# A change to a kernel

A Trainium2 kernel in Tile. Each change is traced through the code before it is run; then its result is given, and at the end why.

## The inputs

From the reference program:

~~~python
D_MODEL = 1024
BATCH = 1
SEQ = 512
DEPTH = 2
HEAD_DIM = 64
PLE_DIM = 256
GRID_W = 64
ROPE_THETA = 10000.0
RMS_EPS = 1e-6
D_FF = 2816
A_HEADS = 12
A_KV_HEADS = 4
A_GROUP = A_HEADS // A_KV_HEADS
A_RADIUS = 128
B_PAIRS = ((128, 1), (512, 4), (2048, 16))
B_SLOTS = 4
B_HEADS = B_SLOTS * len(B_PAIRS)
C_HEADS = D_MODEL // HEAD_DIM
NA_KH = 8
NA_KW = 16
A_Q = A_HEADS * HEAD_DIM
A_KV = A_KV_HEADS * HEAD_DIM
B_W = B_HEADS * HEAD_DIM
AB_IN = A_Q + 2 * A_KV + 3 * B_W
AB_OUT = A_Q + B_SLOTS * HEAD_DIM
C_IN = 3 * C_HEADS * HEAD_DIM
C_OUT = C_HEADS * HEAD_DIM
N_EVEN = (DEPTH + 1) // 2
N_ODD = DEPTH // 2
NEG_INF = -1e30
kernel_name = 'hybrid_banded_dilated_neighbourhood_encoder'
_drawn_inputs = setup_inputs
def setup_inputs(seed: int = 0) -> dict:
    key = jax.random.key(seed)
    ks = jax.random.split(key, 21)
    d = D_MODEL
    def nrm(k, shape, scale):
        return scale * jax.random.normal(k, shape, jnp.float32)
    def gain(k, shape):
        return 1.0 + 0.05 * jax.random.normal(k, shape, jnp.float32)
    return {
        'x': nrm(ks[0], (BATCH, SEQ, d), 1.0),
        'p': nrm(ks[1], (DEPTH, BATCH, SEQ, PLE_DIM), 1.0),
        'norm_ffn1': gain(ks[2], (DEPTH, d)),
        'ffn1_w_gate': nrm(ks[3], (DEPTH, d, D_FF), d ** -0.5),
        'ffn1_w_up': nrm(ks[4], (DEPTH, d, D_FF), d ** -0.5),
        'ffn1_w_down': nrm(ks[5], (DEPTH, D_FF, d), D_FF ** -0.5),
        'norm_mix': gain(ks[6], (DEPTH, d)),
        'w_in_ab': nrm(ks[7], (N_EVEN, d, AB_IN), d ** -0.5),
        'sink_a': nrm(ks[8], (N_EVEN, A_HEADS), 0.5),
        'w_out_ab': nrm(ks[9], (N_EVEN, AB_OUT, d), AB_OUT ** -0.5),
        'w_in_c': nrm(ks[10], (N_ODD, d, C_IN), d ** -0.5),
        'rpb_c': nrm(ks[11], (N_ODD, C_HEADS, 2 * NA_KH - 1, 2 * NA_KW - 1), 0.5),
        'w_out_c': nrm(ks[12], (N_ODD, C_OUT, d), C_OUT ** -0.5),
        'norm_ffn2': gain(ks[13], (DEPTH, d)),
        'ffn2_w_gate': nrm(ks[14], (DEPTH, d, D_FF), d ** -0.5),
        'ffn2_w_up': nrm(ks[15], (DEPTH, d, D_FF), d ** -0.5),
        'ffn2_w_down': nrm(ks[16], (DEPTH, D_FF, d), D_FF ** -0.5),
        'norm_ple': gain(ks[17], (DEPTH, d)),
        'w_ple_gate': nrm(ks[18], (DEPTH, d, d), d ** -0.5),
        'w_ple_proj': nrm(ks[19], (DEPTH, PLE_DIM, d), PLE_DIM ** -0.5),
        'norm_final': gain(ks[20], (d,)),
    }
def setup_inputs(seed=0):
    import zlib
    import numpy as np
    out = dict(_drawn_inputs(seed))
    spreads = {}
    factors = {'norm_mix': 4.055, 'sink_a': 8.0, 'norm_ple': 4.932}
    for name, (base, spread) in spreads.items():
        noise = np.random.default_rng([zlib.crc32(name.encode()), seed]).standard_normal(out[name].shape)
        drawn = base * np.exp(spread * noise) if base else spread * noise
        out[name] = __import__('jax').numpy.asarray(drawn.astype(out[name].dtype))
    for name, factor in factors.items():
        out[name] = (out[name] * factor).astype(out[name].dtype)
    return out
~~~

## The kernel

This version passes the check below. Parts that the changes do not touch are left out, as marked.

~~~python
from contextlib import ExitStack
import numpy as np
import concourse.bass as bass
import concourse.tile as tile
from concourse import mybir
from concourse._compat import with_exitstack
F32 = mybir.dt.float32
F32R = mybir.dt.float32r
BF16 = mybir.dt.bfloat16
AF = mybir.ActivationFunctionType
ALU = mybir.AluOpType
P = 128
T = 512
D = 1024
KC = D // P
DFF = 2816
NF = DFF // P
DEPTH = 2
HD = 64
GRID_W = 64
NA_KH, NA_KW = 8, 16
EPS = 1e-6
NEG = -1e30
NB = T // P
UNIT = 8 * P
N_NORM = 4 * DEPTH + 1
OPEN = 2
PART = .8
WARM = 12
FRONT = 4
FAST = range(5, NF)
SUMS = 0, 1, 2, 3
UP_AT = 3
LEAD = 6
ACTS = 62
TMPS = 8
WR = 5
RPB_W = 48
class Trunk:
    def __init__(self, ctx, tc, io):
        self.tc, self.nc, self.io = tc, tc.nc, io
        pool = lambda name, bufs, **kw: ctx.enter_context(tc.tile_pool(name=name, bufs=bufs, **kw))
        psum = bass.MemoryType.PSUM
        self.cp = pool("const", 1)
        self.sp = pool("small", 2)
        self.ap_ = pool("act", ACTS)
        self.tp = pool("tmp", TMPS)
        self.wr = pool("wraw", WR)
        self.wh = pool("whi", 4)
        self.wl = pool("wlo", 4)
        self.ps = pool("psmm", 3, space=psum)
        self.px = pool("pss", 2, space=psum)
        self.pt = pool("pst", 2, space=psum)
        self.po = pool("pso", 1, space=psum)
        self.dp = pool("dram", 1, space=bass.MemoryType.DRAM)
        self.n = 0
        self.ahead = []
        self.pinned = False
        self.open = {}
    def nm(self, s):
        self.n += 1
        return f"{s}_{self.n}"
    def tmp(self, dt=F32, shape=(P, T)):
        return self.tp.tile(list(shape), dt, tag="tmp", name=self.nm("tmp"))
    def act(self, dt=F32, shape=(P, T)):
        return self.ap_.tile(list(shape), dt, tag="act", name=self.nm("act"))
    def small(self, tag, shape, dt=F32, bufs=2):
        return self.sp.tile(list(shape), dt, tag=tag, name=self.nm(tag), bufs=bufs)
    def bank(self, pool=None, tag="mm"):
        pool = pool or self.ps
        return pool.tile([P, T], F32, tag=tag, name=self.nm(tag))
    def sbank(self):
        return self.bank(self.px, "sc")
    def tbank(self):
        return self.bank(self.pt, "tr")
    def obank(self):
        return self.bank(self.po, "ob")
    def setup(self):
        nc, io = self.nc, self.io
        self.gain = self.cp.tile([P, N_NORM, KC], F32, name="gain")
        nc.scalar.dma_start(self.gain, io["gain"])
        self.ident = self.cp.tile([P, P], F32, name="ident")
        self.ones = self.cp.tile([P, P], F32, name="ones")
        nc.vector.memset(self.ones, 1.0)
        self.mhalf = self.cp.tile([P, 8], F32, name="mhalf")
# ... lines 86 to 91 left out
        for _ in range(WARM):
            nc.tensor.matmul(bank, idle[:, 0:P], idle, start=True, stop=True)
        self.h, units = [], []
        w = io["gu1"][0, 0]
        q = UNIT // 4
        pieces = {0: ((0, 0, q), (0, q, 2 * q)), 1: ((0, 2 * q, UNIT),), UP_AT: ((1, 2 * q, UNIT), (1, 0, 2 * q))}
        self.begin_norm(0)
        self.pinned = True
        for n in range(KC + LEAD):
            if n < KC:
                self.h.append(self.act())
                nc.sync.dma_start(self.h[n], io["xT"][:, n, :])
            if n in (0, UP_AT):
                units.append(self.unit_tiles())
                nc.sync.dma_start(units[-1][0], w[:, :UNIT] if n else w[:, UNIT:])
            c = n - LEAD
            if c >= 0:
                last = self.norm_split(c)
                for j, a, b in pieces.get(c, ()):
                    self.split(*(y[:, a:b] for y in units[j]))
        self.pinned = False
        self.last = last
        self.ahead = [u[1:] for u in units]
        nc.sync.dma_start(self.ident, io["ident"])
    def put(self, ins):
        return self.tc.keep_in_program_order(ins) if self.pinned else ins
    def split(self, src, hi, lo, lo_eng=None):
        self.put(self.nc.scalar.activation(hi, src, AF.Copy))
        self.put((lo_eng or self.nc.vector).tensor_tensor(lo, src, hi.bitcast(F32), op=ALU.subtract))
    def lo_eng(self):
        self.turn = (self.turn + 1) % 3
        return self.nc.vector if self.turn else self.nc.gpsimd
    def unit_tiles(self):
        return (self.wr.tile([P, UNIT], F32, tag="wr", name=self.nm("wr")),
                self.wh.tile([P, UNIT], F32R, tag="wh", name=self.nm("wh")),
                self.wl.tile([P, UNIT], F32R, tag="wl", name=self.nm("wl")))
    def unit(self, src, cols=UNIT, lo_eng=None):
        nc = self.nc
        raw, hi, lo = self.unit_tiles()
        nc.sync.dma_start(raw[:, :cols], src)
        self.split(raw[:, :cols], hi[:, :cols], lo[:, :cols], lo_eng)
        return hi, lo
    def mm3(self, out, stat, mov, start, stop):
        mm = self.nc.tensor.matmul
        mm(out, stat[0], mov[0], start=start, stop=False)
        mm(out, stat[0], mov[1], start=False, stop=False)
        mm(out, stat[1], mov[0], start=False, stop=stop)
    def mm_unit(self, out, u, xs, start, stop):
        for i, x in enumerate(xs):
            w = (u[0][:, i * P:(i + 1) * P], u[1][:, i * P:(i + 1) * P])
            self.mm3(out, w, x, start and i == 0, stop and i == len(xs) - 1)
    def begin_norm(self, k):
        self.k = k
        self.xg = [None] * KC
        self.acc = self.rt = self.rc = None
    def norm_chunk(self, c):
        self.norm_split(c)
        self.norm_square(c)
    def norm_split(self, c):
        nc = self.nc
        h, g = self.h[c], self.gain[:, self.k, c:c + 1]
        if self.k < N_NORM - 1:
            hi, lo = self.act(F32R), self.act(F32R)
            ins = (self.put(nc.scalar.activation(hi, h, AF.Copy, scale=g)),
                   self.put(nc.vector.scalar_tensor_tensor(lo, h, g, hi.bitcast(F32), op0=ALU.mult, op1=ALU.subtract)))
            self.xg[c] = (hi, lo)
            return ins
    def norm_square(self, c):
        nc = self.nc
        sq = self.tmp() if c else self.small("ssq", [P, T], bufs=1)
        ins = nc.scalar.activation(sq, self.h[c], AF.Square)
        if self.k == 0:
            self.tc.keep_in_program_order(ins)
        if c == 0:
            self.acc = sq
        else:
            eng = nc.vector if c == KC - 1 or self.k == 0 else nc.gpsimd
            eng.tensor_tensor(self.acc, self.acc, sq, op=ALU.add)
    def stat(self, tag, cols):
        nc, n = self.nc, len(cols)
        ps = self.tbank()
        for i, x in enumerate(cols):
            nc.tensor.matmul(ps[:, i:i + 1], self.acc[:, x], self.ones[:, 0:1], start=True, stop=True)
        ms, r = self.small("ms", [P, NB]), self.small(tag, [P, NB])
        nc.vector.tensor_scalar(ms[:, :n], ps[:, :n], 1.0 / D, EPS, op0=ALU.mult, op1=ALU.add)
        nc.gpsimd.tensor_tensor(r[:, :n], ms[:, :n], self.mhalf[:, :n], op=ALU.pow)
        return r
    @property
    def rcol(self):
        if self.rc is None:
            self.rc = self.stat("rcol", [slice(i * P, (i + 1) * P) for i in range(NB)])
        return self.rc
    def spread(self, rcol):
        n = rcol.shape[-1]
        rp = self.tbank()[:, :n * P]
        for b in range(n):
            self.nc.tensor.transpose(rp[:, b * P:(b + 1) * P], rcol[:, b:b + 1].broadcast_to([P, P]), self.ident)
        return rp
    @property
    def R(self):
        if self.rt is None:
            self.rt = self.small("R", [P, T], bufs=1)
            self.nc.scalar.activation(self.rt, self.spread(self.rcol), AF.Copy)
        return self.rt
    def pair_front(self, w, m, first, ahead):
        nc = self.nc
        pgu = [self.bank(), self.sbank()]
        for j in range(2):
            u = self.ahead.pop(0) if self.ahead else self.unit(w[:, (1 - j) * UNIT:(2 - j) * UNIT])
            if not (first and m == 0):
                self.mm_pair(pgu[j], u, self.xg, j)
            elif j == 0:
                gate = u
            else:
                for k in range(KC):
                    self.mm_pair(pgu[0], gate, self.xg, 0, (k,))
                    if k >= UP_AT:
                        self.mm_pair(pgu[1], u, self.xg, 1, (k - UP_AT,))
                self.mm_pair(pgu[1], u, self.xg, 1, range(KC - UP_AT, KC))
            if j == 0 and m == 0 and not first:
                self.rcol
        if m == 0 and first:
            with ExitStack() as s:
                for ins in self.last:
                    s.enter_context(self.tc.issue_after(ins.ins))
                self.ahead = [self.unit(ahead[:, (1 - j) * UNIT:(2 - j) * UNIT]) for j in range(2)]
            for c in range(KC):
                self.norm_square(c)
        R = self.R
        t1, t2 = self.tmp(), self.tmp()
        nc.vector.tensor_tensor(t1, pgu[0], R, op=ALU.mult)
        nc.scalar.activation(t1, t1, AF.Silu)
        nc.vector.tensor_tensor(t2, pgu[1], R, op=ALU.mult)
        nc.vector.tensor_tensor(t2, t1, t2, op=ALU.mult)
        return t2
    def mm_pair(self, p, u, xs, j, ks=range(KC)):
        for k in ks:
            c = (k + KC // 2 * j) % KC * P
            self.mm3(p, (u[0][:, c:c + P], u[1][:, c:c + P]), xs[k], k == 0, k == KC - 1)
    def pair(self, w, y):
        nc = self.nc
        pgu = []
        for j in range(2):
            u = self.unit(w[:, (1 - j) * UNIT:(2 - j) * UNIT])
            p = self.sbank() if j else self.bank()
            self.mm_pair(p, u, y, j)
            pgu.append(p)
        t = self.tmp()
        nc.scalar.activation(t, pgu[0], AF.Silu)
        nc.vector.tensor_tensor(t, pgu[1], t, op=ALU.mult)
        return t
    def halves(self, c):
        nc, H = self.nc, T // 2
        v, out = [], []
        for k in (c, c + KC // 2):
            x = self.tmp()
            nc.vector.scalar_tensor_tensor(x, self.h[k], self.gain[:, self.k, k:k + 1], self.R, op0=ALU.mult, op1=ALU.mult)
            out.append(self.split_chunk(x, nc.vector))
            v += [x[:, :H], x[:, H:]]
        b11, b12, b21, b22 = v
        s, r = self.tmp(), self.tmp()
        t1, t2, t3, t4 = s[:, :H], s[:, H:], r[:, :H], r[:, H:]
        tt = nc.vector.tensor_tensor
        stt = nc.vector.scalar_tensor_tensor
        tt(t1, b11, b12, op=ALU.subtract)
        stt(t2, t1, -1.0, b22, op0=ALU.mult, op1=ALU.subtract)
        tt(t3, b22, b12, op=ALU.subtract)
        stt(t4, t2, -1.0, b21, op0=ALU.mult, op1=ALU.subtract)
        return (*out, [self.split_chunk(x, nc.vector) for x in (s, r)])
    def pair_fast(self, w, y, t):
        nc, H = self.nc, T // 2
        half, M = KC // 2, UNIT // 2
        ra, rs = [self.wr.tile([P, UNIT], F32, tag="wr", name=self.nm("wr")) for _ in range(2)]
        rb = self.tp.tile([P, T], F32, tag="rb", name=self.nm("rb"), bufs=2)
        dma = nc.sync.dma_start
        dma(rb, w[:, :M])
        dma(rs, w[:, M:M + UNIT])
        nc.gpsimd.dma_start(rs, w[:, :UNIT], accum_op=ALU.add)
        dma(ra, w[:, UNIT:])
        def parts(raw, n=UNIT):
            hi = self.wh.tile([P, UNIT], F32R, tag="wh", name=self.nm("wh"))
            lo = self.wl.tile([P, UNIT], F32R, tag="wl", name=self.nm("wl"))
            self.split(raw, hi[:, :n], lo[:, :n])
            return hi, lo
        tt = nc.vector.tensor_tensor
# ... lines 277 to 279 left out
        wr = parts(ra)
        l, r = slice(0, H), slice(H, T)
        ab, ed, cb = self.bank(), self.sbank(), self.obank()
        pa, pb, pc, pe, pd = ab[:, l], ab[:, r], cb[:, l], ed[:, l], ed[:, r]
        def product(out, w, off, xs, x, start, stop):
            for k in range(half):
                c = slice(off + k * P, off + (k + 1) * P)
                mm = nc.tensor.matmul
                mm(out, w[0][:, c], xs[k][0][:, x], start=start and k == 0, stop=False, skip_group_check=True)
                mm(out, w[0][:, c], xs[k][1][:, x], start=False, stop=False, skip_group_check=True)
                mm(out, w[1][:, c], xs[k][0][:, x], start=False, stop=stop and k == half - 1, skip_group_check=True)
        t12, t34 = [[t[k][j] for k in range(half)] for j in range(2)]
        gt, up, xy = self.tmp(), self.tmp(), self.tmp()
        product(pa, wa, 0, y[:half], l, True, False)
        product(pb, wa, M, y[half:], l, False, False)
        with self.tc.high_priority():
            copy = nc.scalar.activation(gt[:, l], pb, AF.Copy)
            tt(gt[:, l], pa, gt[:, l], op=ALU.add)
        with self.tc.issue_after(copy.ins):
            wb = parts(rb, M)
        product(pc, ws, M, t34, l, True, True)
        product(pd, ws, 0, t12, l, True, False)
        product(pa, wr, 0, t12, r, False, False)
        with self.tc.high_priority():
            nc.scalar.activation(xy[:, l], pa, AF.Copy)
        product(pe, wb, 0, t34, r, False, True)
        product(pa, wr, M, y[half:], r, False, True)
        tt(xy[:, r], pc, xy[:, l], op=ALU.add)
        two = lambda x: x.rearrange("p (a x) -> p a x", a=2)
        tt(two(up), two(ed), xy[:, r].unsqueeze(1).broadcast_to([P, 2, H]), op=ALU.add)
        nc.scalar.activation(gt[:, r], pa, AF.Copy)
        tt(gt[:, r], pd, gt[:, r], op=ALU.add)
        nc.scalar.activation(gt, gt, AF.Silu)
        nc.vector.scalar_tensor_tensor(gt, up, -1.0, gt, op0=ALU.mult, op1=ALU.mult)
        return gt
    def ffn(self, i, which, k_next):
        nc, io = self.nc, self.io
        gu, dn = io[f"gu{which}"], io[f"dn{which}"]
        first = i == 0 and which == 1
        a, y, t = [], [None] * KC, [None] * (KC // 2)
        if first:
            kept = io["xT"].rearrange("p c t -> c p t")
        else:
            kept = self.dp.tile([KC, P, T], F32, name=f"kept_{i}_{which}")
            for c in range(KC):
                nc.sync.dma_start(kept[c], self.h[c])
        for m in range(NF):
            if m < FRONT:
                r = self.pair_front(gu[i, m], m, first, gu[i, m + 1])
            elif m in FAST:
                r = self.pair_fast(gu[i, m], y, t)
            else:
                r = self.pair(gu[i, m], y)
            ah, al = self.act(F32R), self.act(F32R)
            self.split(r, ah, al)
            a.append((ah, al))
            for c, after in enumerate(SUMS):
                if m == after:
                    y[c], y[c + KC // 2], t[c] = self.halves(c)
        self.begin_norm(k_next)
        for m in range(KC):
            for c in range(m + 1 if m else 0, min(m + 2, KC)):
                self.h[c] = self.act()
                nc.sync.dma_start(self.h[c], kept[c])
            p = self.sbank() if m % 2 else self.bank()
            for s in range(0, NF, 8):
                e = min(NF, s + 8)
                u = self.unit(dn[i, m, :, s * P:e * P], (e - s) * P)
                self.mm_unit(p, u, a[s:e], s == 0, e == NF)
            h = self.h[m]
            nc.vector.scalar_tensor_tensor(h, p, 0.5, h, op0=ALU.mult, op1=ALU.add)
            self.norm_chunk(m)
    def project(self, src):
        u = self.unit(src, lo_eng=self.lo_eng())
        p = self.bank()
        self.mm_unit(p, u, self.xg, True, True)
        return p
    def stack_q(self, q):
        nc = self.nc
        out = []
        for hf in range(2):
            own, oth = slice(hf * HD, (hf + 1) * HD), slice((1 - hf) * HD, (2 - hf) * HD)
            t = self.act(F32R)
            nc.scalar.activation(t[own, :], q[own, :], AF.Copy)
            nc.vector.tensor_tensor(t[oth, :], q[own, :], t[own, :].bitcast(F32), op=ALU.subtract)
            out.append(t)
        return out
    def stack_k(self, k, low):
        nc = self.nc
        out = []
        for hf in range(2):
            own, oth = slice(hf * HD, (hf + 1) * HD), slice((1 - hf) * HD, (2 - hf) * HD)
            t = self.act(F32R)
            nc.scalar.activation(t[own, :], k[own, :], AF.Copy)
            nc.sync.dma_start(t[oth, :].bitcast(F32), t[own, :].bitcast(F32))
            nc.gpsimd.tensor_tensor(low[hf][own, :], k[own, :], t[own, :].bitcast(F32), op=ALU.subtract)
            out.append(t)
        return out
    def lows(self):
        out = []
        for hf in range(2):
            t = self.act(F32R)
            self.nc.gpsimd.memset(t[(1 - hf) * HD:(2 - hf) * HD, :].bitcast(F32), 0.0)
            out.append(t)
        return out
    def residues(self, v):
        out = []
        for r in range(4):
            if r % 2 == 0:
                two = self.act()
            t = two[:, r % 2 * 256:(r % 2 + 1) * 256]
            for b in range(NB):
                self.nc.sync.dma_start(t[b * 32:(b + 1) * 32, :], v[b][r::4, :])
            out.append(t)
        return out
    def project_v(self, src, view, rcol, parts=True):
        nc = self.nc
        banks = [self.bank(), self.bank()]
        ps = [banks[b // 2][:, b % 2 * 256:(b % 2 + 1) * 256] for b in range(NB)]
        for q in range(2):
            u = self.unit(src[:, q * UNIT:(q + 1) * UNIT], lo_eng=self.lo_eng())
            for kk in range(4):
                k = 4 * q + kk
                h, l = (x[:, kk * 256:(kk + 1) * 256] for x in u)
                for b in range(NB):
                    xh, xl = (view(x, b) for x in self.xg[k])
                    first, last = k == 0 and b % 2 == 0, k == KC - 1 and b % 2 == 1
                    nc.tensor.matmul(ps[b], xh, h, start=first, stop=False, skip_group_check=True)
                    nc.tensor.matmul(ps[b], xh, l, start=False, stop=False, skip_group_check=True)
                    nc.tensor.matmul(ps[b], xl, h, start=False, stop=last, skip_group_check=True)
        out = []
        for b in range(NB):
            r = rcol[:, b:b + 1]
            with self.tc.high_priority():
                if not parts:
                    v = self.act()[:, :256]
                    nc.scalar.activation(v, ps[b], AF.Copy, scale=r)
                else:
                    t = self.act(F32R)
                    v = t.rearrange("p (h x) -> p h x", h=4)
                    p = ps[b].rearrange("p (h x) -> p h x", h=4)
                    nc.scalar.activation(v[:, :, 0:HD], p, AF.Copy, scale=r)
                    nc.vector.scalar_tensor_tensor(v[:, :, HD:], p, r, v[:, :, 0:HD].bitcast(F32),
                                                   op0=ALU.mult, op1=ALU.subtract)
                    v = t
            out.append(v)
        return out
    def transposed(self, blocks):
        nc = self.nc
        n = len(blocks) * P
        t = self.tbank()
        for i, b in enumerate(blocks):
            nc.tensor.transpose(t[:, i * P:(i + 1) * P], b, self.ident)
        hi, lo = self.tmp(F32R), self.tmp(F32R)
        with self.tc.high_priority():
            self.split(t[:, :n], hi[:, :n], lo[:, :n])
        return hi[:, :n], lo[:, :n]
    def pv(self, out, v, p, start, stop):
        mm = self.nc.tensor.matmul
        mm(out, v, p[0], start=start, stop=False, skip_group_check=True)
        mm(out, v, p[1], start=False, stop=stop, skip_group_check=True)
    def windows_pv(self, o, es, vcol):
        for x in range(NB):
            qb = range(*self.window(x))
            blocks = []
            for b in qb:
                off = (x - self.window(b)[0]) * P
                blocks.append(es[b][:, off:off + P])
            hi, lo = self.transposed(blocks)
            self.pv(o[:, qb[0] * P:(qb[-1] + 1) * P], vcol(x), (hi, lo), x == 0, x == NB - 1)
    def out_part(self, w, m, mix, cs):
        if m not in self.open:
            self.open[m] = self.unit(w[m]), self.bank() if m < OPEN or m % 2 else self.sbank()
        u, p = self.open[m]
        for c in cs:
            ww = (u[0][:, c * P:(c + 1) * P], u[1][:, c * P:(c + 1) * P])
            self.mm3(p, ww, mix[c], c == 0, c == KC - 1)
        return p
    def out_proj(self, w, mix, done, k_next):
        nc = self.nc
        self.begin_norm(k_next)
        for m in range(KC):
            p = self.out_part(w, m, mix, range(done if m < OPEN else 0, KC))
            del self.open[m]
            nc.vector.tensor_tensor(self.h[m], p, self.h[m], op=ALU.add)
            self.norm_chunk(m)
    def rope(self, p, kind):
        nc = self.nc
        if self.cosr is None:
            self.cosr, self.sinr = self.act(), self.act()
            nc.vector.tensor_tensor(self.cosr, self.rot[0], self.R, op=ALU.mult)
            nc.vector.tensor_tensor(self.sinr, self.rot[1], self.R, op=ALU.mult)
        o, u = self.act(), self.tmp()
        if kind == "n":
            v = w = lambda x: x
        elif kind == "r":
            v, w = (lambda x: x.rearrange("p (r a) -> p a r", r=4)), (lambda x: x.rearrange("p (a r) -> p a r", r=4))
        else:
            v, w = (lambda x: x.rearrange("p (b r a) -> p b a r", b=NB, r=4)), (lambda x: x.rearrange("p (b a r) -> p b a r", b=NB, r=4))
        with self.tc.high_priority():
            nc.vector.tensor_tensor(v(u), w(p), w(self.sinr), op=ALU.mult)
            nc.vector.tensor_tensor(v(o), w(p), w(self.cosr), op=ALU.mult)
        for i in range(4):
            j = i ^ 1
            nc.gpsimd.dma_start(o[i * 32:(i + 1) * 32, :], u[j * 32:(j + 1) * 32, :], accum_op=ALU.add)
        return o
    def scores(self, q, k, hf, b, m):
        nc = self.nc
        lo, hi = self.window(b)
        n, off = (hi - lo) * P, (lo - b + 1) * P
        mask, st = m
        s = self.sbank()
        e = self.act()[:, :n]
        qq, kk = slice(b * P, (b + 1) * P), slice(lo * P, hi * P)
        for i in range(2):
            nc.tensor.matmul(s[:, :n], q[hf][:, qq], k[i][hf][:, kk], start=i == 0, stop=i == 1)
        nc.vector.tensor_tensor_reduce(e, s[:, :n], mask[:, off:off + n], op0=ALU.add, op1=ALU.max, scale=0.125,
                                       scalar=-3e38, accum_out=st)
        return e
    @staticmethod
    def window(b):
        return max(b - 1, 0), min(b + 2, NB)
    def ab(self, k_next):
        nc, io = self.nc, self.io
        cos, sin = self.act(), self.act()
        nc.sync.dma_start(cos, io["cos"])
        nc.sync.dma_start(sin, io["sin"])
        self.rot, self.cosr = (cos, sin), None
        m_a, m_b0, m_br = self.act(), self.act(), self.act()
        nc.sync.dma_start(m_a[:, :384], io["mask_a"])
        nc.sync.dma_start(m_b0[:, :384], io["mask_b0"])
        nc.sync.dma_start(m_br[:, :256], io["mask_br"])
        sink = self.small("sink", [P, 12])
        nc.sync.dma_start(sink, io["sink"].partition_broadcast(P))
        self.turn = 1
        mix = [None] * KC
        w = io["qk_ab"]
        nat = lambda x, b: x[:, b * P:(b + 1) * P]
        v = {}
        t = {}
        def proj(key, i, kind):
            return key, 1, lambda: t.__setitem__(key, self.rope(self.project(w[i]), kind))
        def proj_a(gp):
            def k_step():
                k, low = self.rope(self.project(w[12 + 4 * gp]), "n"), self.lows()
                t["ak", gp] = (self.stack_k(k, low), low)
            def q_step(j):
                t["aq", gp, j] = self.stack_q(self.rope(self.project(w[13 + 4 * gp + j]), "n"))
            return [(("ak", gp), 1, k_step)] + [(("aq", gp, j), 1, lambda j=j: q_step(j)) for j in range(3)]
        def proj_b(sp):
            def q_step():
                t["bq", sp, 0] = self.stack_q(self.rope(self.project(w[6 * sp]), "b"))
            def k_step():
                k, low = self.rope(self.project(w[6 * sp + 1]), "n"), self.lows()
                t["bk", sp, 0] = (self.stack_k(k, low), low)
            steps = [(("bk", sp, 0), 1, k_step), (("bq", sp, 0), 1, q_step)]
            for g in (1, 2):
                steps.append(proj(("bq", sp, g), 6 * sp + 2 * g, "r"))
                steps.append(proj(("bk", sp, g), 6 * sp + 2 * g + 1, "r"))
            return steps
        def proj_v(key, i):
            if i < 2:
                f = lambda: v.__setitem__(key, self.project_v(io["v_ab"][i], nat, self.rcol))
            else:
                f = lambda: v.__setitem__(key, self.residues(
                    self.project_v(io["v_ab"][i], nat, self.rcol, parts=False)))
            return [(key, 2.4, f)]
        a0, a1 = proj_a(0), proj_a(1)
        fill = (a0[:2] + proj_v("va", 0) + a0[2:] + a1 + proj_b(0) + proj_v("vb", 1) + proj_v(("vr", 0), 2)
                + proj_b(1) + proj_v(("vr", 1), 3))
        steps = (self.a_steps(0, t, v, m_a, sink, mix) + self.a_steps(1, t, v, m_a, sink, mix)
                 + self.b_steps(0, t, v, m_b0, m_br, mix) + self.b_steps(1, t, v, m_b0, m_br, mix))
        fill += [(("o", m), PART, lambda m=m: self.out_part(io["o_ab"], m, mix, range(6))) for m in range(OPEN)]
        self.weave(steps, fill, after={("o", 0): 26})
        self.out_proj(io["o_ab"], mix, 6, k_next)
    @staticmethod
    def weave(steps, fill, lead=1, after=()):
        by, after = {}, dict(after)
        for i, (needs, _, _) in enumerate(steps):
            for k in needs:
                by.setdefault(k, i)
        end = len(steps) + lead
        for i in range(len(fill) - 1, 0, -1):
            name, prev = fill[i][0], fill[i - 1][0]
            by[prev] = min(by.get(prev, end), by.get(name, end))
        total, work = sum(f[1] for f in fill), sum(s[1] for s in steps)
        n, done, past = 0, 0, 0
        for i, (_, weight, f) in enumerate(steps):
            while n < len(fill) and after.get(fill[n][0], 0) <= i and (
                    by.get(fill[n][0], end) <= i + lead or (done + fill[n][1]) * work <= past * total):
                done += fill[n][1]
                fill[n][2]()
                n += 1
            f()
            past += weight
        for _, _, f in fill[n:]:
            f()
    def split_chunk(self, raw, lo_eng=None):
        hi, lo = self.act(F32R), self.act(F32R)
        self.split(raw, hi, lo, lo_eng or self.nc.gpsimd)
        return hi, lo
    def a_steps(self, gp, t, v, m_a, sink, mix):
        heads = [(hf, j) for j in range(3) for hf in range(2)]
        es, raw = {}, {}
        def soft(hf, j):
            h = 6 * gp + 3 * hf + j
            es[hf, j] = self.a_soft(t["aq", gp, j], t["ak", gp], hf, sink[:, h:h + 1], m_a)
        def pv(hf, j):
            if hf == 0:
                raw[j] = self.act()
            g = 2 * gp + hf
            o = self.obank()
            self.windows_pv(o, es[hf, j], lambda x: v["va"][x][:, g * P:(g + 1) * P])
            self.half_sum(o, slice(hf * HD, (hf + 1) * HD), raw[j])
            if hf:
                mix[3 * gp + j] = self.split_chunk(raw[j])
        steps = []
        for i in range(len(heads) + 1):
            if i < len(heads):
                steps.append(([("ak", gp), ("aq", gp, heads[i][1])], 1, lambda h=heads[i]: soft(*h)))
            if i:
                steps.append((["va"], 1, lambda h=heads[i - 1]: pv(*h)))
        return steps
    def a_soft(self, q, k, hf, s, m_a):
        nc = self.nc
        st = self.small("st_a", [P, 5, NB])
        mx, neg, den, snk, rd = (st[:, i, :] for i in range(5))
        es = [self.scores(q, k, hf, b, (m_a, mx[:, b:b + 1])) for b in range(NB)]
        nc.vector.tensor_scalar(neg, mx, s, -1.0, op0=ALU.max, op1=ALU.mult)
        nc.vector.tensor_scalar(snk, neg, s, None, op0=ALU.add)
        nc.scalar.activation(snk, snk, AF.Exp)
        for b in range(NB):
# ... lines 612 to 616 left out
        return es
    def b_steps(self, sp, t, v, m_b0, m_br, mix):
        nc = self.nc
        c = {}
        def soft(hf):
# ... lines 622 to 628 left out
            for r in range(0, 4, 2):
                s = self.sbank()
                e = self.act()
                for i in range(2):
                    rr = slice((r + i) * P, (r + i + 1) * P)
                    for g in (1, 2):
                        nc.tensor.matmul(s[:, (2 * i + g - 1) * P:(2 * i + g) * P], t["bq", sp, g][rows, rr],
                                         t["bk", sp, g][rows, rr], start=True, stop=True)
                for i in range(2):
                    x = slice(2 * i * P, 2 * (i + 1) * P)
# ... lines 639 to 646 left out
        def merge():
# ... lines 648 to 655 left out
            nc.vector.tensor_tensor(zs, s0[:, :, 0], st[:, :, 0, 1], op=ALU.max)
            nc.vector.tensor_tensor(w[:, :, 0], s0[:, :, 0], zs, op=ALU.subtract)
            nc.vector.tensor_tensor(w[:, :, 1], st[:, :, 0, 1], zs, op=ALU.subtract)
            nc.scalar.activation(w, w, AF.Exp)
            nc.vector.tensor_tensor(z[:, :, 0], w[:, :, 0], s0[:, :, 1], op=ALU.mult)
# ... lines 661 to 673 left out
        def pv_r():
            o = self.obank()
            for r in range(4):
# ... lines 677 to 683 left out
                for hf in range(2):
                    for g in range(2):
                        i = h = 2 * hf + g
                        nc.tensor.matmul(o[hf * HD:(hf + 1) * HD, r * P:(r + 1) * P],
                                         v["vr", sp][r][:, h * HD:(h + 1) * HD], pt[:, i * P:(i + 1) * P],
                                         start=g == 0, stop=g == 1)
            c["x"] = self.tmp()
            nc.scalar.activation(c["x"], o, AF.Copy)
            c["raw"] = self.act()
        def pv_n(hf):
            s = 2 * sp + hf
            rows = slice(hf * HD, (hf + 1) * HD)
            o = self.obank()
            self.windows_pv(o, c["e0", hf], lambda x: v["vb"][x][:, s * P:(s + 1) * P])
            x0 = self.tmp()
            self.half_sum(o, rows, x0)
            dst = c["raw"][rows, :].rearrange("p (b a r) -> p b a r", b=NB, r=4)
            nc.vector.tensor_tensor(dst, x0[rows, :].rearrange("p (b r a) -> p b a r", b=NB, r=4),
                                    c["x"][rows, :].rearrange("p (r b a) -> p b a r", b=NB, r=4), op=ALU.add)
            if hf:
                mix[6 + sp] = self.split_chunk(c["raw"], nc.vector)
        qk = [(x, sp, g) for x in ("bq", "bk") for g in range(3)]
        return [(qk, 1.5, lambda: soft(0)), (qk, 1.5, lambda: soft(1)), ([], 2, merge),
                ([("vr", sp)], .7, pv_r), (["vb"], 1.2, lambda: pv_n(0)), ([], 1.2, lambda: pv_n(1))]
    def half_sum(self, o, rows, out):
        nc = self.nc
        t = self.tmp()
        with self.tc.high_priority():
            nc.scalar.activation(t[rows, :], o[HD:P, :], AF.Copy)
            nc.vector.tensor_tensor(out[rows, :], o[0:HD, :], t[rows, :], op=ALU.add)
    def c(self, k_next):
        nc, io = self.nc, self.io
        self.rcol
        sel = [[self.act(F32R) for _ in range(2)] for _ in range(2)]
        low = [[self.act(F32R) for _ in range(2)] for _ in range(2)]
        for hf in range(2):
            free = slice((1 - hf) * HD, (2 - hf) * HD)
            for name, dst in (("sel_c", sel), ("mask_c", low)):
                t = self.tmp()
                nc.sync.dma_start(t[free, :], io[name])
                for i in range(2):
                    nc.gpsimd.tensor_copy(dst[i][hf][free, :], t[free, :])
        pad = io["rpb"]
        nr = 2 * NA_KH - 1
        ud = self.dp.tile([NA_KW, 16, 2, nr, 16], F32, name="rpb_u")
        for c in range(NA_KW):
            for g in range(2):
                nc.sync.dma_start(ud[c, :, g], bass.AP(tensor=pad.tensor, offset=pad.offset + NA_KW - 1 - c + 16 * g,
                                                       ap=[[nr * RPB_W, 16], [RPB_W, nr], [1, 16]]))
        uh = ud.rearrange("c h g d r -> c (h g) (d r)")
        nat = lambda x, b: x[:, b * P:(b + 1) * P]
        self.turn = 1
        vs = [None] * 4
        mix, raw, qk, bias, es = [None] * KC, {}, {}, {}, {}
# ... lines 738 to 753 left out
        def proj_k(hp):
            p = self.project(io["qk_c"][2 * hp + 1])
            k = self.tmp()
            with self.tc.high_priority():
                nc.vector.tensor_tensor(k, p, self.R, op=ALU.mult)
            qk["k", hp] = self.stack_k(k, low[hp % 2])
        def soft(hp, hf):
            es[hp, hf] = self.c_soft(qk["q", hp][hf], sel[hp % 2][hf], qk["k", hp][hf], low[hp % 2][hf],
                                     bias[hp][:, hf * 256:(hf + 1) * 256])
        def pv(hp, hf):
            if hf == 0:
                raw[hp] = self.act()
            self.c_pv(2 * hp + hf, hf, es[hp, hf], vs, raw[hp])
        def parts(cs):
            for c in cs:
                mix[c] = self.split_chunk(raw[c], nc.vector if c % 2 else None)
        fill, steps = [], []
# ... lines 771 to 788 left out
        self.weave(steps, fill, lead=2, after={("o", 0): begin})
# ... lines 790 to 792 left out
    def q_pieces(q, *srcs):
        f = lambda a, b: [s[:, a, b] for s in srcs]
        lo, hi = slice(0, 8), slice(8, 16)
        return [(q[:, :, lo], f(slice(0, 32), hi)),
                (q[:, 0:24, hi], f(slice(8, 32), lo)),
                (q[:, 24:32, hi], f(slice(0, 8), lo))]
    def c_soft(self, q, sel, k, low, bias):
        nc = self.nc
        st = self.small("st_c", [P, 4, NB])
# ... lines 802 to 825 left out
        return es
    def c_pv(self, hd, hf, es, vs, raw):
        nc = self.nc
        rows = slice(hf * HD, (hf + 1) * HD)
# ... lines 830 to 849 left out
    def ple(self, i, k_next, regroup):
        nc, io = self.nc, self.io
# ... lines 852 to 857 left out
        for m in range(KC):
# ... lines 859 to 864 left out
            for x in (slice(0, T // 2), slice(T // 2, T)) if half else (slice(0, T),):
# ... lines 866 to 869 left out
                if m == 0:
                    R = self.R
# ... lines 872 to 888 left out
    def regrouped(self, *ab):
        new = self.act()
        nv = new.rearrange("p (j r c) -> p j r c", j=NB, c=16)
        a, b = (x.rearrange("p (r j c) -> p j r c", j=NB, c=16) for x in ab)
        lo, hi = slice(0, 8), slice(8, 16)
        for d, s in ((nv[:, :, :, hi], lambda x: x[:, :, :, lo]),
                     (nv[:, 1:, :, lo], lambda x: x[:, 0:NB - 1, :, hi]),
                     (nv[:, 0, :, lo], lambda x: x[:, NB - 1, :, hi])):
            self.nc.vector.tensor_tensor(d, s(a), s(b), op=ALU.add)
        return new
# ... lines 899 to 912 left out
    def finish(self, x, rcol):
        nc = self.nc
        rp = self.spread(rcol)
        n = x.stop - x.start
        for c in range(0, KC, 2):
            o = self.act()
            for i in range(2):
                g = self.gain[:, N_NORM - 1, c + i:c + i + 1]
                nc.vector.scalar_tensor_tensor(o[:, i * n:(i + 1) * n], self.h[c + i][:, x], g, rp,
                                               op0=ALU.mult, op1=ALU.mult)
            nc.sync.dma_start(self.io["out"][:, c:c + 2, x], o.rearrange("p (c t) -> p c t", c=2))
@with_exitstack
def encoder_trunk(ctx: ExitStack, tc: tile.TileContext, io: dict):
    t = Trunk(ctx, tc, io)
    t.setup()
    for i in range(DEPTH):
        t.ffn(i, 1, 4 * i + 1)
        if i % 2 == 0:
            t.ab(4 * i + 2)
        else:
            t.c(4 * i + 2)
        t.ffn(i, 2, 4 * i + 3)
        t.ple(i, 4 * i + 4, regroup=i == 0)
def _tiles(w):
    k, m = w.shape
    return w.reshape(k // P, P, m // P, P).transpose(2, 1, 0, 3).reshape(m // P, P, k)
def _pairs(g, u):
    g, u = _tiles(g), _tiles(u)
    return np.concatenate([u[:, :, D // 2:], u[:, :, :D // 2], g], axis=2)
def _rows(w):
    k, m = w.shape
    return w.reshape(k // P, P, m).transpose(1, 0, 2).reshape(P, k // P * m)
def _group_order():
    j, r, c = np.meshgrid(np.arange(4), np.arange(T // GRID_W), np.arange(16), indexing="ij")
    return (r * GRID_W + (16 * j - 8 + c) % GRID_W).reshape(-1)
# ... lines 948 to 950 left out
    j, first = np.arange(HD) % half, np.arange(HD) < half
# ... lines 952 to 994 left out
    qa, ka, va, qb, kb, vb = np.split(w, [768, 1024, 1280, 2048, 2816], axis=1)
# ... lines 996 to 1001 left out
    for gp in range(2):
# ... lines 1003 to 1009 left out
    a["o_ab"] = _tiles(np.concatenate(rows + [w_out_ab[0][768:]]))
# ... lines 1011 to 1020 left out
def kernel(**inputs):
# ... lines 1022 to 1025 left out
    io = {}
    for name, a in arrays.items():
        io[name[3:-5]] = nc.dram_tensor(name, a.shape, mybir.dt.from_np(a.dtype), kind="ExternalInput").ap()
    io["out"] = nc.dram_tensor("out_0_dram", (P, KC, T), F32, kind="ExternalOutput").ap()
# ... lines 1030 to 1037 left out
~~~

## The check

Each version is built for the chip and then run in the instruction-level simulator with its race detector on. The run must end, and the outputs must be finite and agree with the reference within bounds. A version can fail by a data race, a semaphore race, a deadlock, NaN or inf, wrong values, a read of memory that it has not written, or a refusal by the build. The simulator fills memory that was never written with NaN and refuses most reads of bytes that still belong to an earlier tile. Tile gives a tile its slot at its first write; tiles of one tag take their slots in the order in which the code first writes them, while other ready work may be reordered; a deadlock over slots is found when the kernel is built.

## Change 1, to the kernel above

~~~diff
--- before.py
+++ after.py
@@ -55,7 +55,7 @@
         self.dp = pool("dram", 1, space=bass.MemoryType.DRAM)
         self.n = 0
         self.ahead = []
-        self.pinned = False
+        self.pinned = self.alone = False
         self.open = {}
     def nm(self, s):
         self.n += 1
@@ -120,7 +120,7 @@
         self.put((lo_eng or self.nc.vector).tensor_tensor(lo, src, hi.bitcast(F32), op=ALU.subtract))
     def lo_eng(self):
         self.turn = (self.turn + 1) % 3
-        return self.nc.vector if self.turn else self.nc.gpsimd
+        return self.nc.vector if self.turn or self.alone else self.nc.gpsimd
     def unit_tiles(self):
         return (self.wr.tile([P, UNIT], F32, tag="wr", name=self.nm("wr")),
                 self.wh.tile([P, UNIT], F32R, tag="wh", name=self.nm("wh")),
@@ -135,11 +135,11 @@
         mm = self.nc.tensor.matmul
         mm(out, stat[0], mov[0], start=start, stop=False)
         mm(out, stat[0], mov[1], start=False, stop=False)
-        mm(out, stat[1], mov[0], start=False, stop=stop)
+        return mm(out, stat[1], mov[0], start=False, stop=stop)
     def mm_unit(self, out, u, xs, start, stop):
         for i, x in enumerate(xs):
             w = (u[0][:, i * P:(i + 1) * P], u[1][:, i * P:(i + 1) * P])
-            self.mm3(out, w, x, start and i == 0, stop and i == len(xs) - 1)
+            self.last_mm = self.mm3(out, w, x, start and i == 0, stop and i == len(xs) - 1)
     def begin_norm(self, k):
         self.k = k
         self.xg = [None] * KC
@@ -372,7 +372,8 @@
             t = self.act(F32R)
             nc.scalar.activation(t[own, :], k[own, :], AF.Copy)
             nc.sync.dma_start(t[oth, :].bitcast(F32), t[own, :].bitcast(F32))
-            nc.gpsimd.tensor_tensor(low[hf][own, :], k[own, :], t[own, :].bitcast(F32), op=ALU.subtract)
+            eng = nc.vector if self.alone else nc.gpsimd
+            eng.tensor_tensor(low[hf][own, :], k[own, :], t[own, :].bitcast(F32), op=ALU.subtract)
             out.append(t)
         return out
     def lows(self):
@@ -511,7 +512,7 @@
         nc.sync.dma_start(m_br[:, :256], io["mask_br"])
         sink = self.small("sink", [P, 12])
         nc.sync.dma_start(sink, io["sink"].partition_broadcast(P))
-        self.turn = 1
+        self.turn, self.alone = 1, True
         mix = [None] * KC
         w = io["qk_ab"]
         nat = lambda x, b: x[:, b * P:(b + 1) * P]
@@ -520,11 +521,18 @@
         def proj(key, i, kind):
             return key, 1, lambda: t.__setitem__(key, self.rope(self.project(w[i]), kind))
         def proj_a(gp):
-            def k_step():
-                k, low = self.rope(self.project(w[12 + 4 * gp]), "n"), self.lows()
+            def k_step(p=None):
+                k, low = self.rope(p or self.project(w[12 + 4 * gp]), "n"), self.lows()
                 t["ak", gp] = (self.stack_k(k, low), low)
-            def q_step(j):
-                t["aq", gp, j] = self.stack_q(self.rope(self.project(w[13 + 4 * gp + j]), "n"))
+            def q_step(j, p=None):
+                t["aq", gp, j] = self.stack_q(self.rope(p or self.project(w[13 + 4 * gp + j]), "n"))
+            if gp == 0:
+                p = [self.project(w[12 + i]) for i in range(2)]
+                with self.tc.issue_after(self.last_mm.ins):
+                    self.R
+                k_step(p[0])
+                q_step(0, p[1])
+                return [(("aq", gp, j), 1, lambda j=j: q_step(j)) for j in (1, 2)]
             return [(("ak", gp), 1, k_step)] + [(("aq", gp, j), 1, lambda j=j: q_step(j)) for j in range(3)]
         def proj_b(sp):
             def q_step():
@@ -545,12 +553,20 @@
                     self.project_v(io["v_ab"][i], nat, self.rcol, parts=False)))
             return [(key, 2.4, f)]
         a0, a1 = proj_a(0), proj_a(1)
-        fill = (a0[:2] + proj_v("va", 0) + a0[2:] + a1 + proj_b(0) + proj_v("vb", 1) + proj_v(("vr", 0), 2)
+        fill = (proj_v("va", 0) + a0 + a1 + proj_b(0) + proj_v("vb", 1) + proj_v(("vr", 0), 2)
                 + proj_b(1) + proj_v(("vr", 1), 3))
         steps = (self.a_steps(0, t, v, m_a, sink, mix) + self.a_steps(1, t, v, m_a, sink, mix)
                  + self.b_steps(0, t, v, m_b0, m_br, mix) + self.b_steps(1, t, v, m_b0, m_br, mix))
         fill += [(("o", m), PART, lambda m=m: self.out_part(io["o_ab"], m, mix, range(6))) for m in range(OPEN)]
-        self.weave(steps, fill, after={("o", 0): 26})
+        for _ in range(2):
+            fill.pop(0)[2]()
+        first = steps[0][2]
+        def behind():
+            with self.tc.issue_after(self.last_mm.ins):
+                first()
+        steps[0] = steps[0][0], steps[0][1], behind
+        self.weave(steps, fill, lead=2, after={("o", 0): 26})
+        self.alone = False
         self.out_proj(io["o_ab"], mix, 6, k_next)
     @staticmethod
     def weave(steps, fill, lead=1, after=()):
@@ -592,7 +608,7 @@
             self.windows_pv(o, es[hf, j], lambda x: v["va"][x][:, g * P:(g + 1) * P])
             self.half_sum(o, slice(hf * HD, (hf + 1) * HD), raw[j])
             if hf:
-                mix[3 * gp + j] = self.split_chunk(raw[j])
+                mix[3 * gp + j] = self.split_chunk(raw[j], self.nc.vector)
         steps = []
         for i in range(len(heads) + 1):
             if i < len(heads):
~~~

### Trace

1. The hunks in order.
 - `__init__` adds the flag `alone`.
 - `lo_eng` and `stack_k` choose the vector engine when `alone` is set (operands `wh`/`wl`, `low[hf]`, all SBUF).
 - `mm3` returns its last matmul; `mm_unit` stores it as `last_mm`.
 - `ab` sets `alone`.
 - `proj_a(0)` now projects K and Q0 at once into two "mm" banks, computes `self.R` under `issue_after`, then ropes and stacks both.
 - `fill` loses those two entries; its first two remaining entries (`va`, `("aq",0,1)`) run before the weave.
 - `steps[0]` is wrapped in `issue_after`.
 - `weave` gets `lead=2`, and `alone` is cleared after it.
 - `a_steps` splits the raw heads on the vector engine.
 No shape changes, and pool "act" keeps `ACTS = 62` slots.

2. New names. `last_mm` is first written by `mm_unit` in the preceding `ffn` and again by each `self.project`, before either `issue_after`. `alone` exists from `__init__`. `k_step(p[0])` and `q_step(0, p[1])` fill `t["ak",0]` and `t["aq",0,0]` before step 0; the pops fill `v["va"]` and `t["aq",0,1]`. Nothing is read before it has a writer.

3. Engine legality. `low[hf][own,:]`, `k[own,:]` and `t[own,:]` all start on the same partition, 0 or 64, so the vector form has both SBUF inputs in one quadrant. `split_chunk(raw[j], self.nc.vector)` uses full tiles. Legal.

4. Do the new edges make a cycle? The `self.R` block traces stat matmuls and transposes on TensorE behind the last matmul of `p[1]`; that matmul needs only `xg`, a unit and a bank. `behind` puts the score matmuls after `project(w[14])`, also traced earlier. Both edges point backwards, so they close.

5. PSUM "mm", three slots: `p[0]`, `p[1]`, first `va` bank; the second `va` bank waits for the rope of `p[0]`. That rope needs R, whose stat and spread use "tr" banks and come before `va` in trace order. It can proceed, so no wait here is circular.

6. Act slots: does the new weave order still fit 62? First what is held throughout group 1 of the A heads: `h` 8, `xg` 16 (later projections need it), `cosr`/`sinr` 2, masks 3. That is 29. Further: `va` 4; `ak` 4 (two stacked, two low); each `aq` 2; `bk0` 4, `bq0` 2, and one each for `bq1`, `bk1`, `bq2`, `bk2`, so B pair 0 is 10; each finished `mix` 2; `vb` 4; each score set `es` 4.

7. The fill rate. Remaining weights: `aq02` 1, group 1 four, pair 0 six, `vb` 2.4, `vr0` 2.4, pair 1 six, `vr1` 2.4, two `o` at 0.8: total 25.8. Work: 24 A steps and 2 × 8.1 = 40.2. The test is `(done + fill[n][1]) * work <= past * total`.
 - i = 0: past is 0, and `by` for `aq02` is 7 > 2, so nothing is run.
 - i = 13: 13 × 25.8 / 40.2 = 8.34, so fill has run through `bq1` (cumulative 8).
 - i = 18: 11.55, through `bk2` (11).
 - i = 20: (11 + 2.4) × 40.2 = 538.7 against 516.0, so `vb` waits.
 - i = 21: 538.7 against 541.8, so `vb` is run before step 21.
 Before the change the total was 31.2 and the 5.4 of early entries were counted: at i = 21 the limit was 16.3, and `bk2` (16.4) had not yet run; `vb` came at i = 25.

8. What is step 21? In a group the order is s0, s1, p0, s2, p1, s3, p2, s4, p3, s5, p4, p5, so group 1 occupies 12 to 23 and step 21 is s5, the last score step. `ak1`, `aq12` and `m_a` are still needed by it.

9. Could an earlier place already fail? At step 13 a plain sum gives 64, which looks too many. However, e0 is freed by the transposes of p0, which use "tr" banks and "tmp" tiles and need no new act slot even though p0 is traced later. With e0 gone the need is 60. At step 17: 29 + 4 + 8 (`ak1`, `aq11`, `aq12`) + 9 + mix 8 = 58, and e3 makes 62 once e2 has been freed: exactly enough. Step 19: 29 + 4 + 6 + 10 + 8 + raw 1 + e4 4 = 62, with e3 freed by p3. Enough again.

10. Now i = 21. After p3, five mix entries are live, so 10 slots. Held: 29 + `va` 4 + `ak1` 4 + `aq12` 2 + pair 0 10 + mix 10 = 59. Grant that e4 has been freed by the transposes of p4 and `raw[1]` by its split. Then `project_v` traces four `t = self.act(F32R)`, which would bring it to 63. After that s5 needs four e tiles, 67.

11. Can anything release a slot in the meantime?
 - `va` waits for the PV matmuls of p5, which need s5's e tiles.
 - `ak1`, `aq12` and `m_a` wait for s5's scores; the first score's output e is an act tile first written after the four `vb` tiles in code order, and only two "sc" banks exist for the scores.
 - `xg`, `cosr`, `sinr` wait for pair 1, whose own tiles come later still.
 - Pair 0, `m_b0` and `m_br` wait for `b_steps`; `soft` is partly unseen, but its printed `e = self.act()` and matmuls on `t["bq", sp, g]` come later too.
 - `mix` and `h` wait for the output projection. The `out_part` entries for c < 6 come after `vr1`.
 The last `vb` tile therefore waits for a slot that only s5 or something after it can give, and s5 waits behind `vb` in the tag's order.

12. Does the count agree with the constant in the passing code? There, at step 21: 29 + 4 + 4 + 2 + pair 0 nine + mix 10 + e5 4 = 62, exactly `ACTS`; with `vb` at i = 25, `va`, `m_a` and group 1 were already free. The old order just fits, and the new one exceeds it by one for `vb` and by five with s5.

13. Remaining places. `lead=2` brings `vr0` to i = 25, one step earlier, adding act pressure in B. The "tmp" pool gains no long-lived tile. The `behind` wrapper changes no memory. Clearing `alone` before `out_proj` touches nothing there.

14. Weighing. Engine choices, names and edges close. The act pool does not: moving 5.4 of weight out of `fill` lets `vb` run before the last A score step, where 59 slots are pinned and four more are demanded. That holds on every schedule, since the tag's order is fixed. The residual doubt is a miscount of five slots, unlikely given the exact fit of the old order. The forecast is a slot deadlock found at the build.

Verdict before the run: it deadlocks (chance of passing: 12 in 100).

### Result

The version deadlocked.

~~~text
DeadlockException: Deadlock detected!
Tile rb_1452_7617 (needed by I-7618, InstDMACopy from kernel.py::267) is waiting for a slot of tag 'rb' of pool 'tmp' (bufs=2); all of that tag's slots are held by rb_1414_7361, rb_1433_7489.
Tile sc_1057_5640 (needed by I-5642, InstMatmult from kernel.py::496) is waiting for a slot of tag 'sc' of pool 'pss' (bufs=2); all of that tag's slots are held by sc_1053_5630, sc_1055_5635.
Tile act_1051_5620 (needed by I-5621, InstDMACopy from kernel.py::393) is waiting for a slot of tag 'act' of pool 'act' (bufs=62); all of that tag's slots are held by act_1022_5442, act_1023_5443, act_1027_5449, act_1029_5454, act_1031_5459, act_1033_5464, act_1035_5469, act_1037_5477, act_1046_5603, act_1047_5605, act_1048_5607, act_1049_5609, act_1050_5611, act_471_2845, act_472_2847, act_483_2935, act_484_2936, act_486_2941, act_497_3029, act_498_3030, act_500_3036, act_511_3124, act_512_3125, act_514_3131, act_525_3219, act_526_3220, act_528_3226, act_539_3314, act_540_3315, act_542_3321,  [cut]
Tile mm_1108_5927 (needed by I-5928, InstMatmult from kernel.py::136) is waiting for a slot of tag 'mm' of pool 'psmm' (bufs=3); all of that tag's slots are held by mm_1068_5681, mm_1083_5795, mm_1102_5888.
Tile wh_1175_6234 (needed by I-6237, InstActivation from kernel.py::119) is waiting for a slot of tag 'wh' of pool 'whi' (bufs=4); all of that tag's slots are held by wh_1106_5922, wh_1112_5961, wh_1118_6000, wh_1172_6180.
Tile wr_1272_6717 (needed by I-6720, InstDMACopy from kernel.py::131) is waiting for a slot of tag 'wr' of pool 'wraw' (bufs=5); all of that tag's slots are held by wr_1174_6233, wr_1227_6514, wr_1248_6587, wr_1258_6639, wr_1265_6678.
If the tiles on a line above must be live at the same time, raise bufs= for their tag or give some of them another tag.
  line 1046, in kernel: with tile.TileContext(nc) as tc:
~~~

## Trying a fix

The act line stops at act_1051, written by the copy in `residues`. Names 1046 to 1049 are the four `v` tiles of `("vr", 0)`, 1050 is its first `two`, 1051 its second. The held list is cut; the count gives `h` 8, `xg` 16, `cosr`/`sinr` 2, two B masks, `vb` 4, mix 12, score tiles 6 from `soft(0)`, seven left of pair 0, `v` 4, `two` 1: 62. All `v` tiles stay until the second `two` is filled; most of the rest waits on `soft(1)`, whose tiles come later. `lead=2` sets this off: it puts `("vr", 0)` at step 25, as the lowered total also does, against 26 before. Step 13 saw the move. After `soft(1)` six score tiles replace seven of pair 0. A repair can hold the entry until 26; gating it in `after` keeps the new lead elsewhere.

~~~diff
--- before.py
+++ after.py
@@ -566,5 +566,5 @@
                 first()
         steps[0] = steps[0][0], steps[0][1], behind
-        self.weave(steps, fill, lead=2, after={("o", 0): 26})
+        self.weave(steps, fill, lead=2, after={("o", 0): 26, ("vr", 0): 26})
         self.alone = False
         self.out_proj(io["o_ab"], mix, 6, k_next)
~~~

At step 26 the need is 24 for `h` and `xg`, 4 for rotations and masks, `vb` 4, mix 12, scores 12, `v` 4 and `two` 2: exactly 62, as in the passing order. The risk is pair 1, now traced whole by step 28: 52 held plus 10 is again 62, relying on `pv_r` having freed its scores. `("vr", 1)` at 31 is the last reader of `xg`, so its projection frees slots. Left-out lines of B leave some doubt. Chance of passing: 73 in 100.

The patched version passed the check.

The run confirms that holding `("vr", 0)` until step 26 lets the build and the whole check pass; the patched version was not run on a chip. The patch cures the fault for the check and gives up one step of lead for that entry. That seven tiles of pair 0 and both B masks are held, and that `pv_r` frees its scores, rests partly on left-out lines. Nothing printed calls for another mend.

## Why change 1 failed

The rule is the check's: tiles of one tag are first written in code order, so a slot that only a later tile's readers can free never comes. Before the change `weave` used its default `lead=1`, which gave i = 26, after the second B `soft`, and with the larger total the rate test was met no earlier: 56 held plus 6 made 62.

On a chip. The build stops while the instructions are being ordered, so no program exists and nothing reaches a chip.

The trace in hindsight. The forecast was right, but by a partly wrong cause: right pool and weave, wrong tile. Steps 10 to 12 decided it.
 Step 10, "Held: ... = 59" and "63", "67": half-0 tiles are finished after s4, so `ak1` is 2 and `aq12` 1, giving 56, and 60 with `vb`. Two e tiles make 62; the remaining score matmuls then free three, and four e tiles end at 61.
 Step 11, "The last `vb` tile therefore waits": it got its slot.
 Step 12, "62, exactly `ACTS`": 59 with those halves gone, and 56 in fact, since the fourth e tile is written after s5's own matmuls have freed the other three. So its "exceeds it by one for `vb` and by five with s5" is false too.
 Step 9, step 17's "58": 57, as `aq11`'s half 0 is done. Step 13's "64" and "60" are one too high in the same way (`aq10`'s half 0 is done after s0), and step 19's "62" counts three half-0 tiles that s4's matmuls free before its fourth e tile; that these places fit is still true.
 Step 14, "holds on every schedule": the slot deadlock does not arise at `vb`, which fits.
 Step 13 named the real move, `vr0` to i = 25, but did not count it. Step 11 leaned on unseen `soft` lines.
 The patched version leaves `vb` at i = 21 and passes, which bears out that `vb` was not the fault.

To carry over. When a change reorders a weave over a nearly full tag, count live slots at every moved entry, including a later one moved by a single step, and count release tile by tile, since halves of one operand set are freed at different steps.
